# Two-layer transformer block with differential attention, delta-rule attention and feed-forward stages

A Trainium2 kernel in Tile, and a series of changes to it. Each change is traced through the code, then its result is given.

The kernel streams weight chunks through `Weights`: a `raw` tile is loaded on `nc.sync`, copied to `hi` on `nc.scalar`, and `rest` subtracts to give `lo`, so that each product with a weight chunk is three F32R matmuls. `proj_f` and `proj_t` run the projections, while generators held by `Order` emit attention, normalization and delta-rule steps between the matmuls on a modelled clock. The large tiles of pool `big` have one slot per tag; `xt` holds tag `R` from the first layer's `merge` projection until `ln2` has read it, and the second layer's masks, scalars and state later take the same slot as one tile `m`. `build` runs `body` under `tc.manual_schedule()`, so each queue keeps the order in which the code emits instructions. Tile adds the semaphores for data and for slot release, and the leases of `Order` bound the temporary tiles and PSUM banks in use.

## The inputs

The reference program's inputs, by name, type and shape:

~~~text
x: float32 [1, 512, 1024]
positions: int32 [1, 512]
w_in: float32 [1, 1024, 5120]
b_gate: float32 [1, 2048]
rel_bias: float32 [1, 8, 257]
lambda_q1: float32 [1, 64]
lambda_k1: float32 [1, 64]
lambda_q2: float32 [1, 64]
lambda_k2: float32 [1, 64]
subln_g: float32 [1, 128]
w_branch_a: float32 [1, 512, 1024]
w_branch_b: float32 [1, 512, 1024]
w_out: float32 [1, 1024, 1024]
ln1_g: float32 [1, 1024]
ln1_b: float32 [1, 1024]
w_ff1: float32 [1, 1024, 4096]
w_ff2: float32 [1, 4096, 1024]
ln2_g: float32 [1, 1024]
ln2_b: float32 [1, 1024]
norm1_w_2: float32 [1, 1024]
w_in_2: float32 [1, 1024, 3592]
conv_qkv_w_2: float32 [1, 4, 1536]
a_log_2: float32 [1, 4]
dt_bias_2: float32 [1, 4]
gdn_norm_w_2: float32 [1, 128]
w_out_2: float32 [1, 1024, 1024]
norm2_w_2: float32 [1, 1024]
w_up_2: float32 [1, 1024, 5632]
ffn_conv_w_2: float32 [1, 3, 5632]
w_down_2: float32 [1, 2816, 1024]
final_norm_w_2: float32 [1024]
~~~

## The kernel

This version passes the check below. Parts that the changes do not touch are left out, as marked.

~~~python
import math
from contextlib import ExitStack
import numpy as np
import concourse.bass as bass
import concourse.tile as tile
from concourse import mybir
F32 = mybir.dt.float32
F32R = mybir.dt.float32r
I32 = mybir.dt.int32
AF = mybir.ActivationFunctionType
ALU = mybir.AluOpType
AX = mybir.AxisListType
PSUM = bass.MemoryType.PSUM
P = 128
S = 512
D = 1024
ALPHA = 2.0 ** 0.25
BIG = 1.0e30
C_BG = 0
C_SUB = C_BG + 16
C_ROT = C_SUB + 1
C_CQ = C_ROT + 4
C_CF = C_CQ + 12 * 4
C_GN = C_CF + 44 * 3
N_COLS = C_GN + 1
N_MASKS = 2 * P + 2 + 64 + 2 * P
LIMIT = {"T": 4, "PT": 2, "ra": 3, "rb": 1, "sc": 2, "tr": 2, "pv": 1}
KN = {'ahead': 3, 'pu': 1.6, 'du': 1.4, 'tr': 1.8, 'gs': 1.0, 'gp': 1.3, 'so': 1.0, 'gf': 1.0, 'ch': 1.3, 'gg': 1.0, 'up': 1.0, 'cv': 1.0, 'ln': 1.0, 'gn': 1.0, 'ro': 1.6, 'a_gap': 6.4, 'd_gap': 5.5, 'l_gap': 4.6, 'p_gap': 4.5, 's_gap': 2.0, 'f_gap': 2.5, 'wlo': 1.2}
class Order:
    def __init__(self):
        self.clock, self.tasks, self.held, self.queues = 0.0, [], {}, {}
    def spawn(self, gen, wait=0.0):
        task = [self.clock + wait, gen]
        self.tasks.append(task)
        return task
    def defer(self, wait, fn):
        def one():
            fn()
            return
            yield
        return self.spawn(one(), wait)
    def step(self, task):
        try:
            task[0] = self.clock + next(task[1])
        except StopIteration:
            self.tasks.remove(task)
    def did(self):
        for task in list(self.tasks):
            if task in self.tasks and task[0] <= self.clock:
                self.step(task)
    def first(self):
        task = min(self.tasks, key=lambda x: x[0])
        self.clock = max(self.clock, task[0])
        if self.clock > 5000:
            raise RuntimeError(f"{self.held} {self.queues} " + str([g.gi_frame.f_locals.get("i") for _, g in self.tasks]) + str([(g.gi_code.co_name, g.gi_frame.f_lineno) for _, g in self.tasks]))
        self.step(task)
    def finish(self, tasks):
        while any(task in self.tasks for task in tasks):
            self.first()
    def ends(self, tasks):
        while any(task in self.tasks for task in tasks):
            yield 0.2
    def force(self, task):
        while task in self.tasks:
            self.step(task)
    def drain(self):
        while self.tasks:
            self.first()
    def lease(self, tag, n=1, urgent=False):
        queue, me = self.queues.setdefault(tag, []), object()
        queue.insert(0 if urgent else len(queue), me)
        while queue[0] is not me or self.held.get(tag, 0) + n > LIMIT[tag]:
            yield 0.1
        queue.pop(0)
        self.held[tag] = self.held.get(tag, 0) + n
    def grab(self, tag):
        while self.held.get(tag, 0) + 1 > LIMIT[tag]:
            self.first()
        self.held[tag] = self.held.get(tag, 0) + 1
    def free(self, tag, n=1):
        self.held[tag] -= n
class Halves:
    def __init__(self, tiles):
        self.tiles = tiles
    def __getitem__(self, key):
        p, k, t = key
        if isinstance(k, slice):
            return self.tiles[k.start // 4][p, k.start % 4:k.start % 4 + k.stop - k.start, t]
        return self.tiles[k // 4][p, k % 4, t]
class Weights:
    def __init__(self, tc, ctx, order, wts, raw_bufs=3, bufs=4, ahead=None):
        self.nc, self.order, self.wts, self.n = tc.nc, order, wts, wts.shape[0]
        self.raw_p = ctx.enter_context(tc.tile_pool(name="wraw", bufs=raw_bufs))
        self.hi_p = ctx.enter_context(tc.tile_pool(name="whi", bufs=bufs))
        self.lo_p = ctx.enter_context(tc.tile_pool(name="wlo", bufs=bufs))
        self.loaded = self.made = self.used = 0
        self.raw, self.parts, self.tasks = {}, {}, {}
        self.raw_bufs, self.ahead = raw_bufs, int(KN["ahead"])
    def load(self, upto):
        while self.loaded < min(upto, self.n):
            c = self.loaded
            t = self.raw_p.tile([P, 1024], F32, tag="raw", name=f"raw{c}")
            self.nc.sync.dma_start(out=t, in_=self.wts[c])
            self.raw[c] = t
            self.loaded += 1
    def make(self, upto):
        while self.made < min(upto, self.n):
            c = self.made
            self.made += 1
            self.load(c + 1)
            hi = self.hi_p.tile([P, 1024], F32R, tag="hi", name=f"whi{c}")
            lo = self.lo_p.tile([P, 1024], F32R, tag="lo", name=f"wlo{c}")
            self.parts[c] = (hi, lo)
            self.nc.scalar.copy(hi, self.raw[c])
            self.tasks[c] = self.order.defer(KN["wlo"], lambda c=c, hi=hi, lo=lo: self.rest(c, hi, lo))
    def rest(self, c, hi, lo):
        self.nc.vector.tensor_tensor(lo, self.raw.pop(c), hi.bitcast(F32), ALU.subtract)
        self.load(c + 1 + self.raw_bufs)
    def take(self, n):
        c = self.used
        self.make(c + (n if n > 1 else 1 + self.ahead))
        for i in range(n):
            self.order.force(self.tasks.pop(c + i))
        self.used += n
        return [self.parts.pop(c + i) for i in range(n)]
def build(tc, A):
    with ExitStack() as ctx:
        with tc.manual_schedule():
            body(tc, ctx, A)
def body(tc, ctx, A):
    nc = tc.nc
    out = A["out"]
    order = Order()
    spawn, defer, did, finish, drain = order.spawn, order.defer, order.did, order.finish, order.drain
    lease, grab, free = order.lease, order.grab, order.free
    W = Weights(tc, ctx, order, A["wts"])
    const = ctx.enter_context(tc.tile_pool(name="const", bufs=1))
    big = ctx.enter_context(tc.tile_pool(name="big", bufs=1))
    att = ctx.enter_context(tc.tile_pool(name="att", bufs=2))
    sm = ctx.enter_context(tc.tile_pool(name="sm", bufs=4))
    ps = ctx.enter_context(tc.tile_pool(name="ps", bufs=1, space=PSUM))
    dram = ctx.enter_context(tc.tile_pool(name="dr", bufs=1, space=bass.MemoryType.DRAM))
# ... lines 143 to 145 left out
    def nm(s):
        uid[0] += 1
        return f"{s}_{uid[0]}"
    def slot(tag, shape=(P, S), dt=F32):
        return big.tile(list(shape), dt, tag=tag, name=nm(tag))
    def tmp(tag, shape=(P, S), dt=F32):
        return att.tile(list(shape), dt, tag=tag, bufs=LIMIT[tag], name=nm(tag))
    def mm():
        return ps.tile([P, S], F32, tag="mm", bufs=3, name=nm("mm"))
    def bank(tag):
        return ps.tile([P, S], F32, tag=tag, bufs=LIMIT[tag], name=nm(tag))
    def small(tag, n=1, dt=F32, bufs=4):
        return sm.tile([P, n], dt, tag=tag, bufs=bufs, name=nm(tag))
    def mmul(o, l, r, start, stop):
        n = 1
        for d in r.shape[1:]:
            n *= d
        order.clock += max(n, 128) / 2400.0 * (1 if l.dtype == F32R else 4)
        nc.tensor.matmul(o, l, r, start=start, stop=stop)
    def transposes(o, srcs):
        for j, s in enumerate(srcs):
            order.clock += 0.109
            nc.tensor.transpose(o[:, j * P:(j + 1) * P], s, ident)
    def mm3(o, l, r, first, last):
        (lh, ll), (rh, rl) = l, r
        mmul(o, lh, rh, first, False)
        mmul(o, lh, rl, False, False)
        mmul(o, ll, rh, False, last)
    def proj_f(n, X, evac, kt=8, halves=None):
        def cols_of(s, k):
            return slice((s * kt + k) * P, (s * kt + k + 1) * P)
        j = 0
        if halves:
            ws = W.take(4)
            os = [mm(), mm(), mm(), bank("pv")]
            for half in range(2):
                halves[half]()
                ts = slice(256 * half, 256 * half + 256)
                for i in range(4):
                    wh, wl = ws[i]
                    for k in range(8):
                        c = cols_of(0, k)
                        mm3(os[i][:, ts], (wh[:, c], wl[:, c]), (X[0][:, k, ts], X[1][:, k, ts]), k == 0, k == 7)
                        if k % 2:
                            did()
                    if half:
                        W.make(W.used + i + 1)
                        evac(i, os[i])
            j = 4
        while j < n:
            (wh, wl), = W.take(1)
            for s in range(8 // kt):
                o = mm()
                for k in range(kt):
                    c = cols_of(s, k)
                    mm3(o, (wh[:, c], wl[:, c]), (X[0][:, k, :], X[1][:, k, :]), k == 0, k == kt - 1)
                    did()
                evac(j, o)
                j += 1
# ... lines 205 to 223 left out
    def whole(X):
        return [(lambda k, x=x: x[:, k, :]) for x in X]
    def split(hi, lo, src):
        nc.scalar.copy(hi, src)
        tt(lo, src, hi.bitcast(F32), ALU.subtract)
    def rsqrt(v, n, eng=None):
        if eng is not None:
            return rsqrt_on(eng, v, n)
        b = small(f"rb{n}", n, I32, 1)
        ts_(b, v.bitcast(I32), 1, None, ALU.logical_shift_right)
        y = small(f"ry{n}", n, I32, 1)
        ts_(y, b, -1.0, float(0x5F3759DF), ALU.mult, ALU.add)
        y = y.bitcast(F32)
# ... lines 237 to 243 left out
        return y
    def rsqrt_on(eng, v, n):
        y, t, h = small(f"gy{n}", n, I32), small(f"gt{n}", n), small(f"gh{n}", n)
        ts_(y, v.bitcast(I32), 1, None, ALU.logical_shift_right)
        ts_(y, y, -1.0, float(0x5F3759DF), ALU.mult, ALU.add)
        eng.tensor_scalar(h, v, -0.5, None, ALU.mult)
        y = y.bitcast(F32)
        for _ in range(3):
            eng.tensor_tensor(t, y, y, ALU.mult)
            eng.tensor_tensor(t, t, h, ALU.mult)
            eng.tensor_scalar(t, t, 1.5, None, ALU.add)
            eng.tensor_tensor(y, y, t, ALU.mult)
        return y
# ... lines 257 to 261 left out
    ident = const.tile([P, P], F32, name="ident")
    nc.sync.dma_start(out=ident, in_=A["ident"])
    cols = const.tile([P, N_COLS], F32, name="cols")
    nc.sync.dma_start(out=cols, in_=A["cols"])
    X = [slot("Xh", (P, 8, S), F32R), slot("Xl", (P, 8, S), F32R)]
# ... lines 267 to 276 left out
    hb = const.tile([P, 16], F32, name="hb")
    lamn = const.tile([P, 1], F32, name="lamn")
    sub8 = const.tile([P, 1], F32, name="sub8")
# ... lines 280 to 320 left out
    def score_max(T, sc, strip, m):
        N = T.shape[1]
        nc.vector.tensor_tensor_reduce(T, sc[:, :N], strip[:, S - N:], -1.0, 3.0e38, ALU.add, ALU.min, accum_out=m)
    def head_pair(N):
        n = 1 if N <= 256 else 2
        def heads(get):
            ts = [get() for _ in range(n)]
            return [ts[0][:, :N], ts[1][:, :N] if n == 2 else ts[0][:, N:2 * N]]
        return n, heads
    def pair_unit(i, hp, q, k, v, strips, pv, dst, may):
        N = (i + 1) * P
# ... lines 332 to 341 left out
        T = heads(lambda: tmp("T"))
# ... lines 343 to 360 left out
        PT = heads(lambda: tmp("PT"))
# ... lines 362 to 385 left out
    def pair_attention(q, k, v, strips, dst, gap, may=lambda: True):
        pv, units = {}, []
        for i in range(4):
            for hp in range(4):
                units.append(spawn(pair_unit(i, hp, q, k, v, strips, pv, dst, may)))
                yield gap
        yield from order.ends(units)
# ... lines 393 to 404 left out
    OA = [slot("E0", (P, 4, S), F32R), slot("E1", (P, 4, S), F32R)]
# ... lines 406 to 415 left out
            def rest():
                yield KN["ro"] * (0.8)
                d = dst[:, j, :]
                b = tmp("rb")
                nc.vector.stream_shuffle(b, a, perm)
                tt(d, a, ropeC, ALU.mult)
                free("ra")
                tt(b, b, ropeS, ALU.mult)
                tt(d, d, b, ALU.add)
# ... lines 425 to 431 left out
    def gate(n):
        def evac(j, o):
            j += n
            g = gt[j // 4][:, j % 4, :]
            act(g, o, AF.Tanh, bias=hb[:, j:j + 1], scale=0.5)
            gates[j] = g
        return evac
    OB = []
    def diff_unit(i, h, pv, keep):
        N = (i + 1) * P
# ... lines 442 to 447 left out
        yield from lease("T", n)
        yield KN["du"] * (0.3)
        m, s2, c = small("m", 2), small("s2"), small("c")
        if i not in keep:
            keep[i] = small("sums4", 4, bufs=2)
        sums = keep[i]
        s1 = sums[:, h:h + 1]
        T = heads(lambda: tmp("T"))
        for e in range(2):
            score_max(T[e], sc[e], keep["mask"], m[:, e:e + 1])
        free("sc", 2)
        yield KN["du"] * (0.2 + N / 480.0)
        for e, s in enumerate((s1, s2)):
            act(T[e], T[e], AF.Exp, bias=m[:, e:e + 1], scale=-1.0, accum_out=s)
        yield KN["du"] * (0.5 + N / 600.0)
        nc.vector.reciprocal(c, s2)
        ts_(c, c, s1, lamn, ALU.mult, ALU.mult)
        stt(T[0], T[1], c, T[0], ALU.mult, ALU.add)
        yield KN["du"] * (0.8 + N / 960.0)
        yield from lease("tr")
        tr = bank("tr")
        transposes(tr, [T[0][:, jt * P:(jt + 1) * P] for jt in range(i + 1)])
        free("T", n)
        yield from lease("PT")
        yield KN["du"] * (0.2)
        PT = tmp("PT")
        nc.scalar.copy(PT[:, :N], tr[:, :N])
        free("tr")
        yield KN["du"] * (0.3 + N / 1200.0)
        if i not in pv:
            pv[i] = None
# ... lines 479 to 489 left out
        yield from lease("ra")
        yield KN["du"] * (0.2)
        rs, ss = small("rs4", 4), small("ss", 4)
        nc.vector.reciprocal(rs, sums)
        O = tmp("ra")
        O3 = O.rearrange("p (h d) -> p h d", h=4)
        tt(O3, o.rearrange("p (h d) -> p h d", h=4), rs.to_broadcast([P, 4, P]), ALU.mult)
        free("pv")
        yield KN["du"] * (1.0)
        for j in range(4):
            act(tmp("rb")[:, :P], O3[:, j, :], AF.Square, accum_out=ss[:, j:j + 1])
        yield KN["du"] * (1.2)
        ts_(ss, ss, 1.0 / 128, 1e-5, ALU.mult, ALU.add)
        r = rsqrt(ss, 4)
        tt(O3, O3, r.to_broadcast([P, 4, P]), ALU.mult)
        yield KN["du"] * (3.5)
        yield from lease("tr")
        tr = bank("tr")
        transposes(tr, [O[:, j * P:(j + 1) * P] for j in range(4)])
        free("ra")
        yield KN["du"] * (0.2)
        tr3 = tr.rearrange("p (j t) -> p j t", j=4)
        hi, lo = (O_.rearrange("p j (q i) -> p j q i", i=4)[:, :, :, i] for O_ in OB)
        act(hi, tr3, AF.Copy, scale=sub8)
        yield KN["du"] * (0.6)
        stt(lo, tr3, sub8, hi.bitcast(F32), ALU.mult, ALU.subtract)
        free("tr")
    def diff_attention(gap):
        pv, keep = {}, {}
        yield from order.ends([attn_a])
        maskb = slot("R")
        keep["mask"] = maskb
        nc.vector.memset(maskb, 0.0)
        nc.vector.memset(maskb[0:64, 448:512], -BIG)
        OB.extend(slot(n, (P, 4, S), F32R) for n in ("H2", "E2"))
        for i in range(4):
            for h in range(4):
                spawn(diff_unit(i, h, pv, keep))
                yield gap
    spawn(diff_attention(KN["d_gap"]))
    proj_f(4, X, gate(0))
    finish([attn_a])
# ... lines 532 to 536 left out
    xt = slot("R", (P, 4, D))
    nc.gpsimd.dma_start(out=xt, in_=A["x"].rearrange("b (t p) d -> p (b t) d", p=P))
    Mt = [[slot(n, (P, 4, S), F32R) for n in a] for a in (("H4", "H5"), ("H6", "E0"))]
    M = [lambda k, m=m: m[k // 4][:, k % 4, :] for m in Mt]
    def merge(j, o):
        g = gates[8 + j]
        stt(g, g, 1.0, o, ALU.add, ALU.mult)
        tt(g, g, gates[j], ALU.add)
        def rest():
            yield 1.4
            act(M[0](j), g, AF.Copy, scale=0.5)
            yield 0.6
            stt(M[1](j), g, 0.5, M[0](j).bitcast(F32), ALU.mult, ALU.subtract)
        merged.append(spawn(rest()))
    merged = []
    proj_f(8, OB, merge, kt=4)
    finish(merged)
    def rows(tag, *names):
        t = slot(tag, (P, len(names), D))
        for i, n in enumerate(names):
            nc.gpsimd.dma_start(out=t[:, i, :], in_=A[n].to_broadcast([P, D]))
        return [t[:, i, :] for i in range(len(names))]
    epss = const.tile([P, 2], F32, name="epss")
    nc.vector.memset(epss[:, 0:1], 1e-5)
    nc.vector.memset(epss[:, 1:2], 1e-6)
    def inv_root(v, scale, eps, res):
        m, q, r, t = (small(f"ir{i}") for i in range(4))
        ts_(m, v, scale, 1e-5 if eps == 0 else 1e-6, ALU.mult, ALU.add)
        act(q, v, AF.Sqrt, bias=epss[:, eps:eps + 1], scale=scale)
        yield KN["ln"] * (0.3)
        nc.vector.reciprocal(r, q)
        ts_(t, r, r, m, ALU.mult, ALU.mult)
        ts_(t, t, -0.5, 1.5, ALU.mult, ALU.add)
        tt(res, t, r, ALU.mult)
    def layer_norm(y, g, b, st):
        mv, r = small("mv", 2), small("lnr")
        nc.vector.bn_aggr(mv, st)
        yield KN["ln"] * (0.2)
        yield from inv_root(mv[:, 1:2], 1.0, 0, r)
        for c in range(2):
            c = slice(c * S, (c + 1) * S)
            stt(y[:, c], y[:, c], mv[:, 0:1], g[:, c], ALU.subtract, ALU.mult)
            stt(y[:, c], y[:, c], r, b[:, c], ALU.mult, ALU.add)
    def rms(y, o, w):
        ss, r = small("rss"), small("rsr")
        act(o, y, AF.Square, accum_out=ss)
        yield KN["ln"] * (1.0)
        yield from inv_root(ss, 1.0 / D, 1, r)
        for c in range(2):
            c = slice(c * S, (c + 1) * S)
            stt(o[:, c], y[:, c], r, w[:, c], ALU.mult, ALU.mult)
    def to_f(y, dst, t):
        ts = slice(t * P, (t + 1) * P)
        for c in range(2):
            yield from lease("sc")
            tr = bank("sc")
            transposes(tr, [y[:, (4 * c + j) * P:(4 * c + j + 1) * P] for j in range(4)])
            split(dst[0][:, 4 * c:4 * c + 4, ts], dst[1][:, 4 * c:4 * c + 4, ts], tr.rearrange("p (j t) -> p j t", j=4))
            free("sc")
    def add_scaled(dst, scale, then=None):
        def evac(g, t, o):
            d = dst[:, t, g * S:(g + 1) * S]
            stt(d, d, scale, o, ALU.mult, ALU.add)
            if then:
                then(g, t)
        return evac
    def each_tile(steps, X, st=None):
        items = {}
        def then(g, t):
            if st:
                nc.vector.bn_stats(st[t][:, 6 * g:6 * g + 6], xt[:, t, g * S:(g + 1) * S])
            if g == 1:
                items[t] = spawn(steps(t, X), 1.4)
        return then, [lambda: finish([items[0], items[1]]), lambda: finish([items[2], items[3]])]
    g1, b1 = rows("E1", "ln1_g", "ln1_b")
    st = [small(f"bn{t}", 12, bufs=1) for t in range(4)]
    X = [slot("Xh", (P, 8, S), F32R), slot("Xl", (P, 8, S), F32R)]
    def ln1(t, X):
        yield from layer_norm(xt[:, t, :], g1, b1, st[t])
        yield KN["ln"] * (2.6)
        yield from to_f(xt[:, t, :], X, t)
    then, halves = each_tile(ln1, X, st)
# ... lines 619 to 622 left out
    def hidden(k, n):
        if n % 4 == 0:
            grp[0] = [slot(f"H{n // 4 + 4 * a}", (P, 4, S), F32R) for a in range(2)]
        hid[k] = [g[:, n % 4, :] for g in grp[0]]
        return hid[k]
    def ff1(half):
        def evac(j, o):
            grab("ra")
            r = tmp("ra")
            act(r, o, AF.Relu)
            hi, lo = hidden(j + 16 * half, j)
            def rest():
                yield 0.8
                yield from lease("T")
                q = tmp("T")
                tt(q, r, r, ALU.mult)
                free("ra")
                yield 0.8
                nc.scalar.copy(hi, q)
                yield 0.8
                tt(lo, q, hi.bitcast(F32), ALU.subtract)
                free("T")
            todo.append(spawn(rest()))
# ... lines 646 to 655 left out
    x2 = dram.tile([P, 4, D], F32, name="x2")
    hn = slot("E0", (P, 2, D))
    X = [slot("Xh", (P, 8, S), F32R), slot("Xl", (P, 8, S), F32R)]
    st = [small(f"bn{t}", 12, bufs=1) for t in range(4)]
    def ln2(t, X):
        yield from layer_norm(xt[:, t, :], g2, b2, st[t])
        yield KN["ln"] * (2.3)
        nc.sync.dma_start(out=x2[:, t, :], in_=xt[:, t, :])
        yield from rms(xt[:, t, :], hn[:, t % 2, :], w1)
        yield KN["ln"] * (1.6)
        yield from to_f(hn[:, t % 2, :], X, t)
    then, halves = each_tile(ln2, X, st)
    proj_t([(0, range(16, 24))], hf, add_scaled(xt, 1.0))
    proj_t([(0, range(24, 32))], hf, add_scaled(xt, 1.0, then))
    proj_t([(1, range(16, 24))], hf, add_scaled(xt, 1.0))
    proj_t([(1, range(24, 32))], hf, add_scaled(xt, 1.0, then))
    def conv(o, c, taps, y):
        act(y, o, AF.Copy, scale=cols[:, c + taps - 1:c + taps])
        yield KN["cv"] * (0.7)
        for d in range(1, taps):
            w = cols[:, c + taps - 1 - d:c + taps - d]
            stt(y[:, d:], o[:, :S - d], w, y[:, d:], ALU.mult, ALU.add)
    misc, fixed = {}, [0]
    def second_inputs():
        m = slot("R", (P, 4 * D))
        at = 0
        for n, w in (("z", 4 * S), ("state", S), ("decayed", S), ("cst", N_MASKS), ("fixed", 4 * D)):
            misc[n] = m[:, at:min(at + w, 4 * D)]
            at += w
        nc.gpsimd.dma_start(out=misc["cst"], in_=A["masks"])
    def keep(w):
        fixed[0] += w
        return misc["fixed"][:, fixed[0] - w:fixed[0]]
    halfs = [slice(0, 64), slice(64, 128)]
    G = {}
    def to_rows(j, o):
        yield from lease("T")
        y = tmp("T")
        yield from conv(o, C_CQ + 4 * j, 4, y)
        yield from lease("ra")
        yield KN["tr"] * (2.2)
        s = tmp("ra")
        act(s, y, AF.Tanh)
        yield KN["tr"] * (0.7)
        stt(y, s, 1.0, y, ALU.add, ALU.mult)
        free("ra")
        yield KN["tr"] * (0.9)
        yield from lease("tr")
        tr = bank("tr")
        transposes(tr, [y[:, t * P:(t + 1) * P] for t in range(4)])
        free("T")
        yield KN["tr"] * (0.2)
        dst, h = G["qkv"][j // 4], j % 4
        nc.vector.tensor_copy(dst[:, :, h, :], tr.rearrange("p (t d) -> p t d", t=4))
        free("tr")
        if j < 8:
            yield KN["tr"] * (0.8)
            for t in range(4):
                n = (j // 4) * 16 + t * 4 + h
                act(tmp("rb")[:, :P], dst[:, t, h, :], AF.Square, accum_out=ssq[:, n:n + 1])
        if j == 7:
            spawn(gdn_pairs(), 1.0)
    def qkv_a(j, o):
        rows_done.append(spawn(to_rows(j, o)))
        if j == 3:
            spawn(gdn_scalars())
    def rep_t(v):
        return v.rearrange("p (o d) -> p o d", o=1).to_broadcast([P, 4, 64])
    def bc(v, h, n):
        return v.rearrange("p (t h) -> p t h", t=4)[:, :, h].to_broadcast([P, 4, n])
    def gdn_scalars():
        def v3(t):
            return t.rearrange("p (t h) -> p t h", t=4)
        def rep_h(v):
            return v.rearrange("p (o h) -> p o h", o=1).to_broadcast([P, 4, 4])
        nc.scalar.copy(wbh, wba)
        yield KN["gs"] * (1.3)
        tt(wbl, wba, wbh.bitcast(F32), ALU.subtract)
        yield KN["gs"] * (1.3)
        yield from lease("pv")
        o = bank("pv")
        for k in range(8):
            c = slice(8 * k, 8 * k + 8)
            mm3(o[0:8, :], (wbh[:, c], wbl[:, c]), (X[0][:, k, :], X[1][:, k, :]), k == 0, k == 7)
        yield KN["gs"] * (0.2)
        nc.scalar.copy(baf, o[0:8, :])
        free("pv")
        yield KN["gs"] * (0.9)
        yield from lease("pv")
        o = bank("pv")
        for t in range(4):
            nc.tensor.transpose(o[:, t * 8:t * 8 + 8], baf[:, t * P:(t + 1) * P], ident[0:8, 0:8])
        yield KN["gs"] * (0.2)
        beta, x, ax, nea = keep(16), keep(16), keep(16), keep(4)
        ba3 = o[:, 0:32].rearrange("p (t c) -> p t c", t=4)
        ts_(v3(beta), ba3[:, :, 0:4], -1.0, 80.0, ALU.mult, ALU.min)
        tt(v3(x), ba3[:, :, 4:8], rep_h(dtb), ALU.add)
        free("pv")
        stt(ax, x, -1.0, x, ALU.mult, ALU.max)
        yield KN["gs"] * (0.7)
        act(beta, beta, AF.Exp)
        act(ax, ax, AF.Exp, scale=-1.0)
        act(nea, alog, AF.Exp)
        yield KN["gs"] * (0.8)
        z, z2, p, g = keep(16), keep(16), keep(16), keep(16)
        ts_(beta, beta, 1.0, None, ALU.add)
# ... lines 762 to 766 left out
        ts_(p, z2, 1.0 / 17, None, ALU.mult)
        yield KN["gs"] * (1.5)
        for d in (15, 13, 11, 9, 7, 5, 3):
            stt(p, p, 1.0 / d, z2, ALU.add, ALU.mult)
        yield KN["gs"] * (1.5)
        stt(p, p, 1.0, z, ALU.add, ALU.mult)
        ts_(x, x, 0.0, None, ALU.max)
        stt(p, p, 2.0, x, ALU.mult, ALU.add)
        stt(v3(g), v3(p), -1.0, rep_h(nea), ALU.mult, ALU.mult)
        yield KN["gs"] * (1.2)
        yield from lease("pv")
        o = bank("pv")
        for i, m in enumerate((cum, ones, first, second)):
            mmul(o[:, 16 * i:16 * i + 16], m, g, True, True)
        yield KN["gs"] * (0.2)
        gc, gam, ke, ge = keep(16), keep(16), keep(16), keep(32)
        nc.vector.tensor_copy(gc, o[:, 0:16])
        tt(ke, o[:, 16:32], gc, ALU.subtract)
        yield KN["gs"] * (0.5)
        act(ge, o[:, 32:64], AF.Exp)
        free("pv")
        act(gam, gc, AF.Exp)
        act(ke, ke, AF.Exp)
        yield KN["gs"] * (0.8)
        tt(ke, ke, beta, ALU.mult)
        G.update(beta=beta, g=g, gc=gc, gam=gam, ke=ke, ge=ge)
    def gdn_pairs():
        la = slot("H3", (P, 2, 4, 4, 64))
        G.update(Lt=la[:, 0], at=la[:, 1])
        w = [slot("E0", (P, 2, 4, 256)), slot("E1", (P, 2, 4, 256))]
        G["WQ"] = [w[h // 2][:, h % 2] for h in range(4)]
        G["KQ"] = slot("E2", (P, 2, 8, 2, 64))
        ts_(ssq, ssq, 1e-6, None, ALU.add)
        r = rsqrt(ssq, 32)
        ts_(r[:, 0:16], r[:, 0:16], 128.0 ** -0.5, None, ALU.mult)
        yield 2.5
        for t in range(4):
            for a, x in ((1, kT), (0, qT)):
                n = 16 * a + 4 * t
                tt(x[:, t], x[:, t], r[:, n:n + 4].to_broadcast([P, 4, P]), ALU.mult)
            yield 1.3
        for h in range(4):
            last = spawn(gdn_pair(h))
            yield KN["p_gap"]
        yield from order.ends([last])
        spawn(gdn_blocks())
    def gdn_pair(h):
# ... lines 814 to 818 left out
        for t in range(4):
            n = 4 * t + h
            for r in halfs:
                mmul(o[r, t * 64:(t + 1) * 64], G["g"][r, n:n + 1].to_broadcast([64, 64]), cum[r, r], True, True)
        ok = bank("tr")
        transposes(ok, [kT[:, t, h, :] for t in range(4)])
        oq = bank("tr")
        transposes(oq, [qT[:, t, h, :] for t in range(4)])
        qd = tmp("T", (P, 4, P))
        nc.gpsimd.tensor_tensor(qd, qT[:, :, h, :], bc(G["gam"], h, P), ALU.mult)
        yield KN["gp"] * (0.2)
        tt(at, o[:, 0:256].rearrange("p (t d) -> p t d", t=4), bc(G["gc"], h, 64), ALU.subtract)
        free("sc")
        stt(at, at, 0.0, rep_t(neg), ALU.min, ALU.add)
        nc.scalar.copy(kq[:, :, 0, :], ok.rearrange("p (n d) -> p n d", n=8))
        nc.scalar.copy(kq[:, :, 1, :], oq.rearrange("p (n d) -> p n d", n=8))
        free("tr", 2)
        yield KN["gp"] * (0.9)
        act(at, at, AF.Exp)
        yield KN["gp"] * (0.4)
# ... lines 839 to 856 left out
    ld = [dram.tile([P, 16, 16], F32, name=f"ld{i}") for i in range(3)]
    def blocks_of(x):
        x3 = x.rearrange("p h t d -> p (h t) d")
        for i in range(8):
            b = 16 * i % x3.shape[2]
            yield slice(16 * i, 16 * i + 16), x3[16 * i:16 * i + 16, :, b:b + 16]
    def level(h, s):
        nc.gpsimd.tensor_tensor(G["C"][:, h].rearrange("p t (a d) -> p t a d", a=2),
                                G["Lt"][:, h].rearrange("p t (o d) -> p t o d", o=1).to_broadcast([P, 4, 2, 64]),
                                lev[s].rearrange("p (o a d) -> p o a d", o=1, a=2).to_broadcast([P, 4, 2, 64]), ALU.mult)
    def gdn_blocks():
        yield 0.6
# ... lines 869 to 886 left out
        for i in range(1, 16):
            w = m[:, 0:i, 0:i]
            tt(w, tb[:, 0:i, 0:i].rearrange("p j c -> p c j"),
               blk[:, 0:i, i].rearrange("p (o j) -> p o j", o=1).to_broadcast([P, i, i]), ALU.mult)
            nc.vector.tensor_reduce(tb[:, i, 0:i], w, AX.X, ALU.add)
            if i % 4 == 3:
# ... lines 893 to 904 left out
        for h in range(4):
            sols.append(spawn(gdn_solve(h)))
            yield KN["s_gap"]
        yield from order.ends(sols)
        G["solved"] = True
        G["uv"] = slot("E2", (P, 4, 4, P))
        ends = []
        for h in range(4):
            ends.append(spawn(gdn_finish(h)))
            yield KN["f_gap"]
        yield from order.ends(ends)
        G["chain"] = spawn(gdn_chain())
    def gdn_solve(h):
        C, U, T = (G[n][:, h] for n in "CUT")
        def prod(lhs, rhs):
            o = bank("sc").rearrange("p (t d) -> p t d", t=4)
            for t in range(4):
                mmul(o[:, t, :], lhs[:, t, :], rhs[:, t, :], True, True)
            return o
        yield from lease("T", 1, True)
        x = tmp("T", (P, 4, P))
        for s in range(2):
            yield from lease("sc", 1, True)
            o = prod(C, T)
            if s == 0:
                level(h, 1)
            yield KN["so"] * (0.2)
            nc.scalar.copy(x, o)
            free("sc")
            yield KN["so"] * (0.8)
            yield from lease("sc", 2 - s, True)
            o = prod(x, U)
            if s == 0:
                o2 = prod(U, x)
            yield KN["so"] * (0.2)
            tt(U, U, o, ALU.subtract)
            free("sc")
            if s == 0:
                tt(T, T, o2, ALU.subtract)
                free("sc")
                yield KN["so"] * (1.3)
        free("T")
    def gdn_finish(h):
        U, WQ = G["U"], G["WQ"][h]
# ... lines 949 to 951 left out
        tt(gk, kT[:, :, h, :], bc(G["gam"], h, P), ALU.mult)
        nc.gpsimd.tensor_tensor(kT[:, :, h, :], kT[:, :, h, :], bc(G["ke"], h, P), ALU.mult)
        o = bank("tr")
        for t in range(4):
            mmul(o[:, t * P:(t + 1) * P], U[:, h, t, :], vT[:, t, h, :], True, True)
        yield KN["gf"] * (0.6)
        nc.scalar.copy(G["uv"][:, :, h, :], o.rearrange("p (t d) -> p t d", t=4))
        free("tr")
        yield from lease("sc", 1, True)
        o = bank("sc").rearrange("p (t d) -> p t d", t=4)
        for t in range(4):
            mmul(o[:, t, :], gk[:, t, :], U[:, h, t, :], True, True)
        free("T")
        yield KN["gf"] * (0.2)
        nc.scalar.copy(WQ[:, :, 0:64], o[:, :, 0:64])
        nc.vector.tensor_copy(WQ[:, :, 192:256], o[:, :, 64:128])
        free("sc")
    second_inputs()
    rows_done = []
    cst = misc["cst"]
    cum, ones = cst[:, 0:P], cst[:, P:2 * P]
    first, second = (cst[:, 2 * P + i:2 * P + i + 1].to_broadcast([P, P]) for i in range(2))
    neg, *lev = (cst[:, 258 + a:258 + b] for a, b in ((0, 64), (64, 192), (192, 320)))
    dtb, alog, ssq = keep(4), keep(4), keep(32)
    nc.gpsimd.dma_start(out=dtb, in_=A["dt_bias_2"].to_broadcast([P, 4]))
    nc.gpsimd.dma_start(out=alog, in_=A["a_log_2"].to_broadcast([P, 4]))
    qT, kT, vT = G["qkv"] = [slot(f"H{i}", (P, 4, 4, P)) for i in range(3)]
    baf = big.tile([8, S], F32, tag="H3", name="baf")
    wba = keep(64)
    wbh = sm.tile([P, 64], F32R, tag="wbh", bufs=1, name="wbh")
    wbl = sm.tile([P, 64], F32R, tag="wbl", bufs=1, name="wbl")
    nc.gpsimd.dma_start(out=wba, in_=A["w_ba"])
    proj_f(12, X, qkv_a, halves=halves)
    qd = slot("H4", (P, 4, S))
    kd = slot("H5", (P, 4, S))
    vd = slot("H6", (P, 4, S))
    proj_f(4, X, lambda j, o: act(qd[:, j, :], o, AF.Copy, scale=0.125))
    proj_f(4, X, lambda j, o: nc.vector.tensor_copy(kd[:, j, :], o))
    def gdn_chain():
        uv, kend = G["uv"], kT
        u_all = slot("H0", (P, 4, 4, P))
        og = G["og"] = slot("H2", (P, 4, S))
        normed = []
        state, decayed = misc["state"], misc["decayed"]
        st4 = state.rearrange("p (h d) -> p h d", h=4)
        nc.vector.memset(state, 0.0)
        ge3 = G["ge"].rearrange("p (a t h) -> p a t h", a=2, t=4)
        for n in range(8):
            t, a = n // 2, n % 2
            r, ro = halfs[a], halfs[1 - a]
            u = u_all[r, t]
            yield from lease("sc", 1, True)
            o = bank("sc")
            o3 = o.rearrange("p (h d) -> p h d", h=4)
            for h in range(4):
                mmul(o3[:, h, :], G["WQ"][h][:, t, a * P:(a + 1) * P], st4[:, h, :], True, True)
            nc.gpsimd.tensor_tensor(decayed.rearrange("p (h d) -> p h d", h=4), st4,
                                    ge3[:, a, t, :].to_broadcast([P, 4, P]), ALU.mult)
            yield KN["ch"] * (0.2)
            tt(u, uv[r, t], o3[r], ALU.subtract)
            nc.scalar.copy(og[ro, t, :], o[ro, :])
            free("sc")
            yield KN["ch"] * (0.8)
            if n < 7:
                yield from lease("tr", 1, True)
                s = bank("tr")
                for h in range(4):
                    mmul(s[:, h * P:(h + 1) * P], kend[r, t, h, :], u[:, h, :], True, True)
                yield KN["ch"] * (0.2)
                tt(state, decayed, s, ALU.add)
                free("tr")
            yield from lease("sc", 1, True)
            o = bank("sc")
            for h in range(4):
                mmul(o[ro, h * P:(h + 1) * P], G["at"][r, h, t, :], u[:, h, :], True, True)
            yield KN["ch"] * (0.4)
            tt(og[ro, t, :], og[ro, t, :], o[ro, :], ALU.add)
            free("sc")
            if a:
# ... lines 1031 to 1038 left out
    def gdn_norm(t):
        og = G["og"][:, t, :]
        ss = small("gss", 4)
        for h in range(4):
            act(tmp("rb")[:, :P], og[:, h * P:(h + 1) * P], AF.Square, accum_out=ss[:, h:h + 1])
        yield KN["gn"] * (1.2)
        nc.gpsimd.tensor_scalar(ss, ss, 4.0 / 128, 4e-6, ALU.mult, ALU.add)
        r = rsqrt(ss, 4, nc.gpsimd)
        o3 = og.rearrange("p (h d) -> p h d", h=4)
        nc.gpsimd.tensor_tensor(o3, o3, r.to_broadcast([P, 4, P]), ALU.mult)
    def gdn_gate(t):
        og = G["og"]
# ... lines 1051 to 1053 left out
        transposes(tr, [og[:, t, j * P:(j + 1) * P] for j in range(4)])
        yield KN["gg"] * (0.2)
        tr4 = tr.rearrange("p (j a t) -> p j a t", j=4, a=2)
        q = tmp("ra", (P, 4, 2, 64))
# ... lines 1058 to 1060 left out
        free("tr")
        yield KN["gg"] * (0.8)
        ts = slice(t * P, (t + 1) * P)
        q = q.rearrange("p j a t -> p j (a t)")
        nc.scalar.copy(OA[0][:, :, ts], q)
        yield KN["gg"] * (0.6)
        tt(OA[1][:, :, ts], q, OA[0][:, :, ts].bitcast(F32), ALU.subtract)
        free("ra")
    def silu_z(j, o):
        grab("ra")
        a = tmp("ra")
        act(a, o, AF.Tanh, scale=0.5)
        def rest():
            yield 0.7
            stt(szF[:, j, :], a, 1.0, o, ALU.add, ALU.mult)
            free("ra")
        z_done.append(spawn(rest()))
    def dilated():
        while "solved" not in G:
            yield 0.2
        strip = G["Lt"].rearrange("p h t d -> p (h t d)")[:, 0:S]
        nc.gpsimd.dma_start(out=strip, in_=A["strip"])
        yield 2.0
        yield from pair_attention(qd, kd, vd, lambda h: strip, OB, KN["l_gap"], lambda: "z" in G)
    z_done, OA, OB = [], [], []
    szF = misc["z"].rearrange("p (j t) -> p j t", j=4)
    proj_t([(0, range(8))], whole(X), lambda g, t, o: nc.scalar.copy(vd[:, t, :], o))
    spawn(dilated())
# ... lines 1089 to 1101 left out
    X = [Halves([slot(n, (P, 4, S), F32R) for n in a]) for a in (("E0", "E1"), ("H3", "H7"))]
    def rms2(t, X):
        yield from rms(xt[:, t, :], hn[:, t % 2, :], w2)
        yield KN["ln"] * (1.5)
        yield from to_f(hn[:, t % 2, :], X, t)
# ... lines 1107 to 1109 left out
    def up_tile(j, o, k, parts):
# ... lines 1111 to 1125 left out
        free("T")
    def up(k0):
        def evac(j, o):
            k = k0 + j // 2
            todo.append(spawn(up_tile(j, o, k, hidden(k, k - k0) if j % 2 else None)))
        return evac
# ... lines 1132 to 1140 left out
    def final(t, X):
        yield from rms(xt[:, t, :], y[:, t % 2, :], w3)
        nc.sync.dma_start(out=out.rearrange("b (t p) d -> p (b t) d", p=P)[:, t, :], in_=y[:, t % 2, :])
# ... lines 1144 to 1148 left out
def host(inputs):
    import numpy as np
    I = {k: np.asarray(v) for k, v in inputs.items()}
    chunks = []
    def f8(w, c0, n):
        for j in range(n):
            a = w[:, c0 + j * P:c0 + (j + 1) * P].reshape(8, P, P)
            chunks.append(a.transpose(1, 0, 2).reshape(P, 1024))
    def f4(w):
        for j in range(w.shape[1] // 256):
            a = w[:, j * 256:(j + 1) * 256].reshape(4, P, 2, P)
            chunks.append(a.transpose(1, 2, 0, 3).reshape(P, 1024))
    def tt(w, c0, groups, ks):
        for g in range(groups):
            for k in list(ks)[::2]:
                a = w[k * P:(k + 2) * P, c0 + g * S:c0 + (g + 1) * S].reshape(2, P, S)
                chunks.append(a.transpose(1, 0, 2).reshape(P, 1024))
# ... lines 1166 to 1196 left out
    def taps(v):
        return v.reshape(v.shape[0], -1, P).transpose(2, 1, 0).reshape(P, -1)
    def per(v):
        return v.reshape(-1, P).T
# ... lines 1201 to 1223 left out
    A = {
# ... lines 1225 to 1240 left out
def kernel(**inputs):
# ... lines 1242 to 1247 left out
    for name, a in host(inputs).items():
        arrays[f"in_{name}_dram"] = a
        aps[name] = nc.dram_tensor(f"in_{name}_dram", a.shape, _mybir.dt.from_np(a.dtype), kind="ExternalInput").ap()
    aps["out"] = nc.dram_tensor("out_0_dram", (1, S, D), F32, kind="ExternalOutput").ap()
# ... lines 1252 to 1256 left out
~~~

## The check

Each version is built for the chip and then run in the instruction-level simulator with its race detector on. The run must end, and the outputs must be finite and agree with the reference within bounds. A version can fail by a data race (a PSUM bank conflict among them), a semaphore race, a deadlock, NaN or inf, wrong values, a read of memory that it has not written, or a refusal by the build. The simulator fills memory that was never written with NaN and refuses most reads of bytes that still belong to an earlier tile. Tile gives a tile its slot at its first write; tiles of one tag take their slots in the order in which the code first writes them, while other ready work may be reordered; a deadlock over slots is found when the kernel is built.

## Change 1, to the kernel above

~~~diff
--- before.py
+++ after.py
@@ -25,7 +25,7 @@
 N_COLS = C_GN + 1
 N_MASKS = 2 * P + 2 + 64 + 2 * P
 LIMIT = {"T": 4, "PT": 2, "ra": 3, "rb": 1, "sc": 2, "tr": 2, "pv": 1}
-KN = {'ahead': 3, 'pu': 1.6, 'du': 1.4, 'tr': 1.8, 'gs': 1.0, 'gp': 1.3, 'so': 1.0, 'gf': 1.0, 'ch': 1.3, 'gg': 1.0, 'up': 1.0, 'cv': 1.0, 'ln': 1.0, 'gn': 1.0, 'ro': 1.6, 'a_gap': 6.4, 'd_gap': 5.5, 'l_gap': 4.6, 'p_gap': 4.5, 's_gap': 2.0, 'f_gap': 2.5, 'wlo': 1.2}
+KN = {'p0': 12, 'q0': 48, 'p1': 56, 'q1': 60, 'p2': 120, 'q2': 150, 'p3': 156, 'q3': 160, 'ahead': 3, 'pu': 1.6, 'du': 1.4, 'tr': 1.8, 'gs': 1.5, 'gp': 1.3, 'so': 1.0, 'gf': 1.0, 'ch': 1.3, 'gg': 1.0, 'up': 1.0, 'cv': 1.0, 'ln': 1.0, 'gn': 1.0, 'ro': 1.6, 'a_gap': 6.4, 'd_gap': 5.5, 'l_gap': 4.6, 'p_gap': 4.5, 's_gap': 2.0, 'f_gap': 2.5, 'wlo': 1.2}
 class Order:
     def __init__(self):
         self.clock, self.tasks, self.held, self.queues = 0.0, [], {}, {}
@@ -114,7 +114,8 @@
             self.nc.scalar.copy(hi, self.raw[c])
             self.tasks[c] = self.order.defer(KN["wlo"], lambda c=c, hi=hi, lo=lo: self.rest(c, hi, lo))
     def rest(self, c, hi, lo):
-        self.nc.vector.tensor_tensor(lo, self.raw.pop(c), hi.bitcast(F32), ALU.subtract)
+        eng = self.nc.gpsimd if any(KN[f"p{i}"] <= c < KN[f"q{i}"] for i in range(4)) else self.nc.vector
+        eng.tensor_tensor(lo, self.raw.pop(c), hi.bitcast(F32), ALU.subtract)
         self.load(c + 1 + self.raw_bufs)
     def take(self, n):
         c = self.used
@@ -682,7 +683,6 @@
         for n, w in (("z", 4 * S), ("state", S), ("decayed", S), ("cst", N_MASKS), ("fixed", 4 * D)):
             misc[n] = m[:, at:min(at + w, 4 * D)]
             at += w
-        nc.gpsimd.dma_start(out=misc["cst"], in_=A["masks"])
     def keep(w):
         fixed[0] += w
         return misc["fixed"][:, fixed[0] - w:fixed[0]]
@@ -716,6 +716,8 @@
         if j == 7:
             spawn(gdn_pairs(), 1.0)
     def qkv_a(j, o):
+        if j == 0:
+            second_loads()
         rows_done.append(spawn(to_rows(j, o)))
         if j == 3:
             spawn(gdn_scalars())
@@ -973,14 +975,16 @@
     first, second = (cst[:, 2 * P + i:2 * P + i + 1].to_broadcast([P, P]) for i in range(2))
     neg, *lev = (cst[:, 258 + a:258 + b] for a, b in ((0, 64), (64, 192), (192, 320)))
     dtb, alog, ssq = keep(4), keep(4), keep(32)
-    nc.gpsimd.dma_start(out=dtb, in_=A["dt_bias_2"].to_broadcast([P, 4]))
-    nc.gpsimd.dma_start(out=alog, in_=A["a_log_2"].to_broadcast([P, 4]))
     qT, kT, vT = G["qkv"] = [slot(f"H{i}", (P, 4, 4, P)) for i in range(3)]
     baf = big.tile([8, S], F32, tag="H3", name="baf")
     wba = keep(64)
     wbh = sm.tile([P, 64], F32R, tag="wbh", bufs=1, name="wbh")
     wbl = sm.tile([P, 64], F32R, tag="wbl", bufs=1, name="wbl")
-    nc.gpsimd.dma_start(out=wba, in_=A["w_ba"])
+    def second_loads():
+        nc.gpsimd.dma_start(out=wba, in_=A["w_ba"])
+        nc.gpsimd.dma_start(out=dtb, in_=A["dt_bias_2"].to_broadcast([P, 4]))
+        nc.gpsimd.dma_start(out=alog, in_=A["a_log_2"].to_broadcast([P, 4]))
+        nc.gpsimd.dma_start(out=misc["cst"], in_=A["masks"])
     proj_f(12, X, qkv_a, halves=halves)
     qd = slot("H4", (P, 4, S))
     kd = slot("H5", (P, 4, S))
~~~

The change sends the `lo` subtraction in `rest` to `nc.gpsimd` for four chunk ranges, raises `gs`, and issues four input DMAs from `second_loads`, called when `qkv_a` gets `j == 0`. Two things are to be checked: whether `wba`, `dtb`, `alog` and `misc["cst"]` are written before their first readers, and whether no subtraction that `xt`'s last readers depend on is queued behind a DMA waiting for slot `R`.

All four buffers are column ranges of `m = slot("R", (P, 4 * D))`, and `second_loads` holds one DMA for each. In `proj_f` with `halves`, `evac(i, os[i])` runs only `if half`, and `j == 0` is its first call. `gdn_scalars`, which first reads `wba`, `dtb`, `alog` and `cum`, is spawned at `j == 3`; `gdn_pairs`, which leads to `neg` and `lev`, at `j == 7`. Every write precedes its readers in the code, and Tile makes each reader wait for the DMA's completion.

`xt` holds the one slot of `R` until `ln2` has stored it to `x2` and `rms` has read it for four tiles. `halves[0]()` finishes items 0 and 1, and `halves[1]()` finishes items 2 and 3, before that first `evac`. The `raw` loads ahead of those stores on `nc.sync` reach chunk c + 6 and need subtractions up to c + 3, all emitted when `W.take(4)` returns, before either half. So the first DMA waits only for instructions emitted before it. Later subtractions on `nc.gpsimd` stand behind it, but no reader of `xt` needs them.

Verdict: it passes the check.

Result: the version passed the check.

## Change 2, on top of change 1

~~~diff
--- before.py
+++ after.py
@@ -683,6 +683,7 @@
         for n, w in (("z", 4 * S), ("state", S), ("decayed", S), ("cst", N_MASKS), ("fixed", 4 * D)):
             misc[n] = m[:, at:min(at + w, 4 * D)]
             at += w
+        nc.gpsimd.dma_start(out=misc["cst"], in_=A["masks"])
     def keep(w):
         fixed[0] += w
         return misc["fixed"][:, fixed[0] - w:fixed[0]]
~~~

The change issues a DMA of the masks into `misc["cst"]` from `second_inputs`, in addition to the one in `second_loads`. Two things are to be checked: whether the second write of `misc["cst"]` is ordered against every read of `cum`, `ones`, `neg` and `lev`, and whether `xt` can release slot `R` without any `nc.gpsimd` subtraction from `rest` that stands behind the added DMA.

`second_loads` writes `misc["cst"]` at `j == 0`, and the added DMA writes the same masks earlier. The readers start in `gdn_scalars`, spawned at `j == 3`, so Tile orders both writes before them.

`xt` holds the one slot of tag `R`, so the added DMA stops the `nc.gpsimd` queue until `xt` is released. One reader of `xt` is the `nc.sync` store to `x2`, emitted at least 1.4 + 0.2 + 0.3 + 2.3 = 4.2 clock units after a tile's evacuation: for the last tile, after `W.take(4)`.

By the shapes, 24 q, k, v, 16 gate, 8 `OA` and `OB`, 8 `M` and 64 feed-forward chunks come first, so `take(4)` starts at 120, inside `p2`. Its fourth chunk's `hi` reuses, of four slots, that of the chunk `proj_t` reads last; its `rest`, deferred by 1.2, is forced in `take`, behind the DMA. It then emits a `raw` load while the fourth chunk and the two loaded after it hold all 3 slots. The store stands behind this load, the load needs the subtraction, the subtraction stands behind the DMA, and the DMA needs the store.

Verdict: it deadlocks.

Result: the version deadlocked.

~~~text
DeadlockException: Deadlock detected!
Tile R_702_5740 (needed by I-5741, InstDMACopy from kernel.py::686) is waiting for a slot of tag 'R' of pool 'big' (bufs=1); all of that tag's slots are held by R_453_2712.
Tile raw126_5749 (needed by I-5750, InstDMACopy from kernel.py::103) is waiting for a slot of tag 'raw' of pool 'wraw' (bufs=3); all of that tag's slots are held by raw123_5680, raw124_5714, raw125_5730.
If the tiles on a line above must be live at the same time, raise bufs= for their tag or give some of them another tag.
  line 1257, in kernel: with _tile.TileContext(nc) as tc:
~~~

## Change 3, on top of change 1

~~~diff
--- before.py
+++ after.py
@@ -25,7 +25,7 @@
 N_COLS = C_GN + 1
 N_MASKS = 2 * P + 2 + 64 + 2 * P
 LIMIT = {"T": 4, "PT": 2, "ra": 3, "rb": 1, "sc": 2, "tr": 2, "pv": 1}
-KN = {'p0': 12, 'q0': 48, 'p1': 56, 'q1': 60, 'p2': 120, 'q2': 150, 'p3': 156, 'q3': 160, 'ahead': 3, 'pu': 1.6, 'du': 1.4, 'tr': 1.8, 'gs': 1.5, 'gp': 1.3, 'so': 1.0, 'gf': 1.0, 'ch': 1.3, 'gg': 1.0, 'up': 1.0, 'cv': 1.0, 'ln': 1.0, 'gn': 1.0, 'ro': 1.6, 'a_gap': 6.4, 'd_gap': 5.5, 'l_gap': 4.6, 'p_gap': 4.5, 's_gap': 2.0, 'f_gap': 2.5, 'wlo': 1.2}
+KN = {'p0': 0, 'q0': 0, 'p1': 0, 'q1': 0, 'p2': 0, 'q2': 0, 'p3': 0, 'q3': 0, 'ahead': 3, 'pu': 1.6, 'du': 1.4, 'tr': 1.8, 'gs': 1.5, 'gp': 1.3, 'so': 1.0, 'gf': 1.0, 'ch': 1.3, 'gg': 1.0, 'up': 1.0, 'cv': 1.0, 'ln': 1.0, 'gn': 1.0, 'ro': 1.6, 'a_gap': 6.4, 'd_gap': 5.5, 'l_gap': 4.6, 'p_gap': 4.5, 's_gap': 2.0, 'f_gap': 2.5, 'wlo': 1.2}
 class Order:
     def __init__(self):
         self.clock, self.tasks, self.held, self.queues = 0.0, [], {}, {}
@@ -683,6 +683,7 @@
         for n, w in (("z", 4 * S), ("state", S), ("decayed", S), ("cst", N_MASKS), ("fixed", 4 * D)):
             misc[n] = m[:, at:min(at + w, 4 * D)]
             at += w
+        nc.gpsimd.dma_start(out=misc["cst"], in_=A["masks"])
     def keep(w):
         fixed[0] += w
         return misc["fixed"][:, fixed[0] - w:fixed[0]]
~~~

The change empties the four chunk ranges in `KN`, so `rest` always subtracts on `nc.vector`, and issues an additional DMA of the masks into `misc["cst"]` from `second_inputs`. Two things are to be checked: whether the last readers of `xt` in slot `R` depend on nothing queued on `nc.gpsimd` behind that DMA, and whether both writes of `misc["cst"]` are ordered before its readers.

With all eight bounds at 0, the test `KN[f"p{i}"] <= c < KN[f"q{i}"]` is `0 <= c < 0`, false for every chunk, so `rest` always takes `self.nc.vector`. `xt` holds the one slot of `R`, and the added DMA waits for it on `nc.gpsimd`. The readers left are those of `ln2`: the normalization, the `nc.sync` store to `x2`, and `rms`; none of these printed steps, nor `to_f`, which must read `hn` before a later `rms` rewrites it, names `nc.gpsimd`. The `raw` loads ahead of the store on `nc.sync`, like the first-half matmuls, wait for a copy on `nc.scalar` and a subtraction on `nc.vector`. From `second_inputs()` until `halves[1]()` returns, no other instruction touches the new tile in `R`. The DMA therefore holds up nothing that it waits for, and `xt` is released.

`second_loads` writes `misc["cst"]` again at `j == 0`. The first reader is `gdn_scalars`, spawned at `j == 3`, with the matmuls over `cum`, `ones`, `first` and `second`; `neg` and `lev` follow from `gdn_pairs`, spawned at `j == 7`. Both writes bring `A["masks"]` and stand before every reader in the code, so Tile makes the readers wait for both completions.

Verdict: it passes the check.

Result: the version passed the check.

## Change 4, on top of change 1

~~~diff
--- before.py
+++ after.py
@@ -975,6 +975,8 @@
     first, second = (cst[:, 2 * P + i:2 * P + i + 1].to_broadcast([P, P]) for i in range(2))
     neg, *lev = (cst[:, 258 + a:258 + b] for a, b in ((0, 64), (64, 192), (192, 320)))
     dtb, alog, ssq = keep(4), keep(4), keep(32)
+    nc.gpsimd.dma_start(out=dtb, in_=A["dt_bias_2"].to_broadcast([P, 4]))
+    nc.gpsimd.dma_start(out=alog, in_=A["a_log_2"].to_broadcast([P, 4]))
     qT, kT, vT = G["qkv"] = [slot(f"H{i}", (P, 4, 4, P)) for i in range(3)]
     baf = big.tile([8, S], F32, tag="H3", name="baf")
     wba = keep(64)
~~~

The change issues additional DMAs of `dtb` and `alog` before the `proj_f` call that takes `qkv_a`, keeping those in `second_loads`. Two things are to be checked: whether the `lo` parts that the first-half matmuls read can be made while these DMAs wait for `xt` to release slot `R`, and whether the repeated writes of `dtb` and `alog` are ordered before `gdn_scalars` reads them.

The added `dtb` DMA is the first write of `m`, so it waits on `nc.gpsimd` for `xt` to release the one slot of `R`. The Trainium skill's DMA page states that such a wait is held by the issuing sequencer before dispatch, so the queue stops there. By the shapes, 24 q, k, v, 16 gate, 16 output and 64 feed-forward chunks are used before, so `W.take(4)` starts at chunk 120, inside `p2`. The fourth chunk's `hi` reuses, of four slots, the one that `proj_t` reads last, and its `rest`, deferred by 1.2, is forced in `take`, after the DMA. Its `lo` cannot be made.

That `rest` also emits a `raw` load on `nc.sync`, while the fourth chunk and the two loaded after it hold all 3 slots. `ln2` stores the last tile of `xt` at least 4.2 clock units after its evacuation, behind that load. The DMA needs the store, the store the load, the load the subtraction, and the subtraction the DMA: the circle is closed.

The repeated writes are ordered: both stand before `gdn_scalars`, spawned at `j == 3`.

Verdict: it deadlocks.

Result: the version deadlocked.

~~~text
DeadlockException: Deadlock detected!
Tile R_702_5740 (needed by I-5741, InstDMACopy from kernel.py::978) is waiting for a slot of tag 'R' of pool 'big' (bufs=1); all of that tag's slots are held by R_453_2712.
Tile raw126_5750 (needed by I-5751, InstDMACopy from kernel.py::103) is waiting for a slot of tag 'raw' of pool 'wraw' (bufs=3); all of that tag's slots are held by raw123_5680, raw124_5714, raw125_5730.
If the tiles on a line above must be live at the same time, raise bufs= for their tag or give some of them another tag.
  line 1258, in kernel: with _tile.TileContext(nc) as tc:
~~~

## Change 5, on top of change 1

~~~diff
--- before.py
+++ after.py
@@ -114,8 +114,7 @@
             self.nc.scalar.copy(hi, self.raw[c])
             self.tasks[c] = self.order.defer(KN["wlo"], lambda c=c, hi=hi, lo=lo: self.rest(c, hi, lo))
     def rest(self, c, hi, lo):
-        eng = self.nc.gpsimd if any(KN[f"p{i}"] <= c < KN[f"q{i}"] for i in range(4)) else self.nc.vector
-        eng.tensor_tensor(lo, self.raw.pop(c), hi.bitcast(F32), ALU.subtract)
+        self.nc.vector.tensor_tensor(lo, self.raw.pop(c), hi.bitcast(F32), ALU.subtract)
         self.load(c + 1 + self.raw_bufs)
     def take(self, n):
         c = self.used
@@ -975,6 +974,8 @@
     first, second = (cst[:, 2 * P + i:2 * P + i + 1].to_broadcast([P, P]) for i in range(2))
     neg, *lev = (cst[:, 258 + a:258 + b] for a, b in ((0, 64), (64, 192), (192, 320)))
     dtb, alog, ssq = keep(4), keep(4), keep(32)
+    nc.gpsimd.dma_start(out=dtb, in_=A["dt_bias_2"].to_broadcast([P, 4]))
+    nc.gpsimd.dma_start(out=alog, in_=A["a_log_2"].to_broadcast([P, 4]))
     qT, kT, vT = G["qkv"] = [slot(f"H{i}", (P, 4, 4, P)) for i in range(3)]
     baf = big.tile([8, S], F32, tag="H3", name="baf")
     wba = keep(64)
~~~

The change makes `rest` subtract every chunk on `nc.vector` and issues additional DMAs of `dtb` and `alog` before the `proj_f` call that takes `qkv_a`. Two things are to be checked: whether both writes of `dtb` and `alog` are ordered before `gdn_scalars` reads them, and whether everything that must run before `xt` releases slot `R` is free of the `nc.gpsimd` queue behind these DMAs.

The added DMAs write `dtb` and `alog` before `proj_f(12, X, qkv_a, halves=halves)`, and `second_loads` writes the same values at `j == 0`. `gdn_scalars` is spawned at `j == 3`; it reads `dtb` in `tt(v3(x), ba3[:, :, 4:8], rep_h(dtb), ALU.add)` and `alog` in `act(nea, alog, AF.Exp)`. Both writes of each buffer precede its reader in the code, so Tile makes the reader wait for both completions.

The first added DMA waits on `nc.gpsimd` until `xt` gives up the one slot of `R`. What that needs is `ln2` on four tiles: the normalization, the `nc.sync` store to `x2`, and `rms`. A `raw` load may stand ahead of a store on `nc.sync`; it needs the copy on `nc.scalar` and the subtraction, which `rest` now emits as `self.nc.vector.tensor_tensor` for every chunk. The first-half matmuls get their `lo` parts from the same queue. Until `halves[1]()` has finished items 2 and 3, the only printed `nc.gpsimd` instructions after the DMAs' place would be subtractions, and there are none. The DMAs wait, `xt` is read to the end, and the slot passes to `m`.

Verdict: it passes the check.

Result: the version passed the check.
